# Merge stage of the second branch: DRAM accumulation replaced by an SBUF load and a Vector add, second-gate loads moved to another queue, and the C12 copy and its weighing moved earlier

A Trainium2 kernel in raw Bass, reviewed for correctness before it was run.

## The reference

~~~python
import jax
import jax.numpy as jnp
from jax import lax
import numpy as np
D_MODEL = 2048
BATCH = 1
SEQ = 512
DEPTH = 1
N_META = 16
POOL_GROUPS = 4
POOL_WINDOWS = (2, 4, 8, 16)
POOL_WIDTH = D_MODEL // 2
POOL_GROUP_DIM = POOL_WIDTH // POOL_GROUPS
DN_HEADS = 16
DN_HEAD_DIM = 128
DN_WIDTH = DN_HEADS * DN_HEAD_DIM
CONV_WIDTH = 4
CHUNK = 64
NORM_EPS = 1e-6
IN_SPLIT_SIZES = (POOL_WIDTH, POOL_WIDTH, DN_WIDTH, DN_WIDTH, DN_WIDTH, DN_WIDTH, DN_HEADS, DN_HEADS, D_MODEL, D_MODEL)
IN_COLS = 2 * POOL_WIDTH + 4 * DN_WIDTH + 2 * DN_HEADS + 2 * D_MODEL
kernel_name = "hybrid_pool_gated_deltanet_block"
def rmsnorm(x, w):
    xf = x.astype(jnp.float32)
    y = xf * lax.rsqrt(jnp.mean(xf * xf, axis=-1, keepdims=True) + NORM_EPS)
    return (y * w.astype(jnp.float32)).astype(x.dtype)
def l2norm(x):
    return x * lax.rsqrt(jnp.sum(x * x, axis=-1, keepdims=True) + NORM_EPS)
def causal_multiscale_pool(u, mix_w, scale):
    Bsz, L, _ = u.shape
    uf = u.astype(jnp.float32)
    csum = jnp.concatenate([jnp.zeros((Bsz, 1, POOL_WIDTH), jnp.float32), jnp.cumsum(uf, axis=1)], axis=1)
    t = jnp.arange(1, L + 1)
    pooled = []
    for gi, w in enumerate(POOL_WINDOWS):
        c = csum[..., gi * POOL_GROUP_DIM:(gi + 1) * POOL_GROUP_DIM]
        lag = jnp.pad(c, ((0, 0), (w, 0), (0, 0)))[:, :L + 1]
        cnt = jnp.minimum(t, w).astype(jnp.float32)[None, :, None]
        pooled.append((c[:, 1:] - lag[:, 1:]) / cnt)
    pooled = jnp.concatenate(pooled, axis=-1) - uf
    pooled = pooled.reshape(Bsz, L, POOL_GROUPS, POOL_GROUP_DIM)
    mixed = jnp.einsum('blgc,gcd->blgd', pooled, mix_w.astype(jnp.float32)).reshape(Bsz, L, POOL_WIDTH)
    return mixed * scale.astype(jnp.float32)
def causal_depthwise_conv_silu(x, w):
    K = w.shape[0]
    L = x.shape[1]
    xp = jnp.pad(x, ((0, 0), (K - 1, 0), (0, 0)))
    y = xp[:, K - 1:K - 1 + L] * w[K - 1]
    for kk in range(K - 1):
        y = y + xp[:, kk:kk + L] * w[kk]
    return jax.nn.silu(y)
def chunk_gated_delta_rule(q, k, v, beta, g):
    Bsz, Lp, H, Dk = q.shape
    Dv = v.shape[-1]
    N = Lp // CHUNK
    def to_chunks(t):
        return jnp.moveaxis(t.reshape((Bsz, N, CHUNK) + t.shape[2:]), 3, 1)
    q, k, v, beta, g = to_chunks(q), to_chunks(k), to_chunks(v), to_chunks(beta), to_chunks(g)
    gcum = jnp.cumsum(g, axis=-1)
    causal = jnp.tril(jnp.ones((CHUNK, CHUNK), bool))
    strict = jnp.tril(jnp.ones((CHUNK, CHUNK), bool), -1)
    diff = gcum[..., :, None] - gcum[..., None, :]
    decay = jnp.where(causal, jnp.exp(jnp.where(causal, diff, 0.0)), 0.0)
    k_beta = k * beta[..., None]
    v_beta = v * beta[..., None]
    lmat = jnp.where(strict, jnp.einsum('bhncd,bhnsd->bhncs', k_beta, k) * decay, 0.0)
    eye = jnp.eye(CHUNK, dtype=jnp.float32)
    tmat = lax.linalg.triangular_solve(eye + lmat, jnp.broadcast_to(eye, lmat.shape), left_side=True, lower=True)
    u_c = jnp.einsum('bhncs,bhnsd->bhncd', tmat, v_beta)
    w_c = jnp.einsum('bhncs,bhnsd->bhncd', tmat, k_beta * jnp.exp(gcum)[..., None])
    qk = jnp.where(causal, jnp.einsum('bhncd,bhnsd->bhncs', q, k) * decay, 0.0)
    q_dec = q * jnp.exp(gcum)[..., None]
    k_dec = k * jnp.exp(gcum[..., -1:] - gcum)[..., None]
    g_last = jnp.exp(gcum[..., -1])
    def step(S, xs):
        u_i, w_i, q_i, k_i, qk_i, gl_i = xs
        v_new = u_i - jnp.einsum('bhcd,bhde->bhce', w_i, S)
        o_i = jnp.einsum('bhcd,bhde->bhce', q_i, S) + jnp.einsum('bhcs,bhse->bhce', qk_i, v_new)
        S = S * gl_i[..., None, None] + jnp.einsum('bhcd,bhce->bhde', k_i, v_new)
        return S, o_i
    xs = tuple(jnp.moveaxis(t, 2, 0) for t in (u_c, w_c, q_dec, k_dec, qk, g_last))
    S0 = jnp.zeros((Bsz, H, Dk, Dv), jnp.float32)
    _, o = lax.scan(step, S0, xs)
    o = jnp.transpose(o, (1, 0, 3, 2, 4))
    return o.reshape(Bsz, Lp, H, Dv)
def gated_deltanet_branch(q, k, v, z, b, a, conv_w, A_log, dt_bias, norm_w):
    Bsz, L, _ = q.shape
    qkv = causal_depthwise_conv_silu(jnp.concatenate([q, k, v], axis=-1), conv_w)
    q, k, v = jnp.split(qkv.astype(jnp.float32), 3, axis=-1)
    heads = lambda t: t.reshape(Bsz, L, DN_HEADS, DN_HEAD_DIM)
    q = l2norm(heads(q)) * (DN_HEAD_DIM ** -0.5)
    k = l2norm(heads(k))
    v = heads(v)
    beta = jax.nn.sigmoid(b.astype(jnp.float32))
    g = -jnp.exp(A_log.astype(jnp.float32)) * jax.nn.softplus(a.astype(jnp.float32) + dt_bias.astype(jnp.float32))
    pad = (-N_META) % CHUNK
    front = lambda t: jnp.pad(t, ((0, 0), (pad, 0)) + ((0, 0),) * (t.ndim - 2))
    o = chunk_gated_delta_rule(front(q), front(k), front(v), front(beta), front(g))[:, pad:]
    o = rmsnorm(o, norm_w) * jax.nn.silu(heads(z.astype(jnp.float32)))
    return o.reshape(Bsz, L, DN_WIDTH)
def hybrid_layer(h, norm_w, w_in, conv_w, A_log, dt_bias, pool_mix, pool_scale, dn_norm_w, w_pool_out, w_dn_out, w_o):
    xn = rmsnorm(h, norm_w)
    proj = xn @ w_in
    splits = np.cumsum(IN_SPLIT_SIZES[:-1]).tolist()
    u_pool, z_pool, q, k, v, z_dn, b, a, gate_pool, gate_dn = jnp.split(proj, splits, axis=-1)
    y_pool = (causal_multiscale_pool(u_pool, pool_mix, pool_scale) * jax.nn.silu(z_pool.astype(jnp.float32))).astype(h.dtype)
    y_dn = gated_deltanet_branch(q, k, v, z_dn, b, a, conv_w, A_log, dt_bias, dn_norm_w).astype(h.dtype)
    merged = jax.nn.sigmoid(gate_pool) * (y_pool @ w_pool_out) + jax.nn.sigmoid(gate_dn) * (y_dn @ w_dn_out)
    return h + merged @ w_o
def setup_inputs(seed: int = 0) -> dict:
    key = jax.random.key(seed)
    ks = jax.random.split(key, 14)
    nrm = jax.random.normal
    x = nrm(ks[0], (BATCH, SEQ, D_MODEL), jnp.float32)
    meta_tokens = nrm(ks[1], (N_META, D_MODEL), jnp.float32)
    norm_w = 1.0 + 0.02 * nrm(ks[2], (DEPTH, D_MODEL), jnp.float32)
    w_in = nrm(ks[3], (DEPTH, D_MODEL, IN_COLS), jnp.float32) * D_MODEL ** -0.5
    conv_w = nrm(ks[4], (DEPTH, CONV_WIDTH, 3 * DN_WIDTH), jnp.float32) * CONV_WIDTH ** -0.5
    A_log = jnp.log(jax.random.uniform(ks[5], (DEPTH, DN_HEADS), jnp.float32, minval=1.0, maxval=16.0))
    dt = jnp.exp(jax.random.uniform(ks[6], (DEPTH, DN_HEADS), jnp.float32, minval=float(np.log(1e-3)), maxval=float(np.log(1e-1))))
    dt_bias = dt + jnp.log(-jnp.expm1(-dt))
    pool_mix = nrm(ks[7], (DEPTH, POOL_GROUPS, POOL_GROUP_DIM, POOL_GROUP_DIM), jnp.float32) * POOL_GROUP_DIM ** -0.5
    pool_scale = 1.0 + 0.02 * nrm(ks[8], (DEPTH, POOL_WIDTH), jnp.float32)
    dn_norm_w = 1.0 + 0.02 * nrm(ks[9], (DEPTH, DN_HEAD_DIM), jnp.float32)
    w_pool_out = nrm(ks[10], (DEPTH, POOL_WIDTH, D_MODEL), jnp.float32) * POOL_WIDTH ** -0.5
    w_dn_out = nrm(ks[11], (DEPTH, DN_WIDTH, D_MODEL), jnp.float32) * DN_WIDTH ** -0.5
    w_o = nrm(ks[12], (DEPTH, D_MODEL, D_MODEL), jnp.float32) * D_MODEL ** -0.5
    final_norm_w = 1.0 + 0.02 * nrm(ks[13], (D_MODEL,), jnp.float32)
    return {"x": x, "meta_tokens": meta_tokens, "norm_w": norm_w, "w_in": w_in, "conv_w": conv_w,
            "A_log": A_log, "dt_bias": dt_bias, "pool_mix": pool_mix, "pool_scale": pool_scale,
            "dn_norm_w": dn_norm_w, "w_pool_out": w_pool_out, "w_dn_out": w_dn_out, "w_o": w_o,
            "final_norm_w": final_norm_w}
def reference(x, meta_tokens, norm_w, w_in, conv_w, A_log, dt_bias, pool_mix, pool_scale, dn_norm_w, w_pool_out, w_dn_out, w_o, final_norm_w):
    Bsz = x.shape[0]
    meta = jnp.broadcast_to(meta_tokens.astype(x.dtype)[None], (Bsz, N_META, D_MODEL))
    h = jnp.concatenate([meta, x], axis=1)
    for i in range(DEPTH):
        h = hybrid_layer(h, norm_w[i], w_in[i], conv_w[i], A_log[i], dt_bias[i], pool_mix[i], pool_scale[i],
                         dn_norm_w[i], w_pool_out[i], w_dn_out[i], w_o[i])
    return rmsnorm(h[:, N_META:], final_norm_w)
_drawn_inputs = setup_inputs
def setup_inputs(seed=0):
    import zlib
    import numpy as np
    out = dict(_drawn_inputs(seed))
    spreads = {}
    factors = {'norm_w': 4.377, 'pool_scale': 8.0, 'dn_norm_w': 8.0, 'final_norm_w': 2.777}
    for name, (base, spread) in spreads.items():
        noise = np.random.default_rng([zlib.crc32(name.encode()), seed]).standard_normal(out[name].shape)
        drawn = base * np.exp(spread * noise) if base else spread * noise
        out[name] = jnp.asarray(drawn.astype(out[name].dtype))
    for name, factor in factors.items():
        out[name] = (out[name] * factor).astype(out[name].dtype)
    return out
~~~

## The kernel before

This version passed the check below.

Parts that the change does not touch are left out, as marked.

~~~python
from contextlib import ExitStack
import concourse.bass as bass
from concourse import mybir
F32 = mybir.dt.float32
F32R = mybir.dt.float32r
ALU = mybir.AluOpType
ACT = mybir.ActivationFunctionType
AX_X = mybir.AxisListType.X
P = 128
D = 2048
SEQ = 512
META = 16
T = SEQ + META
HALF = SEQ // 2
MH = META // 2
TH = HALF + MH
KT = D // P
KH = KT // 2
PW = 1024
GROUPS = 4
GD = PW // GROUPS
WINDOWS = (2, 4, 8, 16)
HEADS = 16
PAIRS = HEADS // 2
HD = 128
DNW = HEADS * HD
TAPS = 4
C = 128
NCH = SEQ // C
SLOTS = 2 * NCH
XC = SLOTS * C
XCM = XC + 2 * META
BS = 16
NB = C // BS
NBLK = SLOTS * NB + 2
BROW = BS * C + BS
LOWC = 64
EPS = 1e-6
NEG = -3.0e4
COL_U, COL_ZP = 0, PW
COL_Q, COL_K, COL_V, COL_Z = 2 * PW, 2 * PW + DNW, 2 * PW + 2 * DNW, 2 * PW + 3 * DNW
COL_BA = 2 * PW + 4 * DNW
COL_GATE = COL_BA + 2 * HEADS
CW = 256
UK = 8
CB = 512
NCB = D // CB
NEXT = 0
ORDER = (7, 6, 2, 5, 4, 3, NEXT)
ORDER_LAST = (7, 6, 2, 5, 4, 3)
ORDER_EARLY = (7, 6, 2, 5, 4, NEXT, 3)
ORDER_ALONE = (NEXT,)
EIGHT_FIRST = ("eight products, its own P1 first",)
EIGHT_SECOND = ("eight products, B22 first",)
EIGHT = ("eight products",)
REST = ((4, 1, "b"), (4, 5, "c"), (5, 1, "b"), (5, 5, "c"), (6, 3, "c"), (6, 2, "b"), (7, 3, "c"), (7, 2, "b"),
# ... lines 57 to 72 left out
AHEAD = 4
RINGS = 5
HK = KH // 2
CP_PAIR0 = 2 * GROUPS
CP_GATE0 = CP_PAIR0 + 4 * PAIRS
NGATE = 2 * D // CW
TABLES_AT = 2
NCP = CP_GATE0 + NGATE
PRE = NCP
DN0 = PRE + 1
END = DN0 + D // CW
RA, RB, RE, RF = range(4)
# ... lines 85 to 109 left out
def finished(b):
    return b - (b > PRE)
def base_of(b):
    return counted(b, "chunk")
ALL_CHUNKS = base_of(NCP)
ALL_SPLITS = counted(NCP, "split")
# ... lines 116 to 129 left out
CI = 0
CUP = CI + P
CEPS = CUP + C
CODD = CEPS + 1
NCONST = CODD + 1
CU, CONES = NCONST, NCONST + P
CSEL = CONES + P
CZERO = CSEL + P
NZERO = -(-NBLK * BROW // P)
NCOLS = CZERO + NZERO
NTILE_CONV = 3 * HEADS
ROW_NORM, ROW_PS, ROW_DN = 2 * NTILE_CONV, 2 * NTILE_CONV + KT, 2 * NTILE_CONV + KT + PW // P
NROW_A, NROW_B = ROW_DN + 1, 2 * NTILE_CONV
BETA, GCUM, NEG_EG, EG, EDEC, GL = range(6)
NKIND = 6
NSLOT = SLOTS + 2
# ... lines 146 to 162 left out
def build(nc, x, meta_tokens, norm_w, w_in, conv_w, A_log, dt_bias, pool_mix, pool_scale, dn_norm_w,
          w_pool_out, w_dn_out, w_o, final_norm_w, consts, out):
    gates_d = nc.dram_tensor("gates_scratch", (2 * D, SEQ), F32, kind="Internal").ap()
    y_d = nc.dram_tensor("branch_scratch", (PW + DNW, SEQ), F32, kind="Internal").ap()
    g_d = nc.dram_tensor("gate_sum_scratch", (PAIRS, NSLOT, C), F32, kind="Internal").ap()
    head_d = nc.dram_tensor("head_scratch", (PAIRS, 8, P, T), F32, kind="Internal").ap()
    gram_d = nc.dram_tensor("gram_scratch", (P, NZERO), F32, kind="Internal").ap()
    pool_d = nc.dram_tensor("pool_out_scratch", (D, SEQ), F32, kind="Internal").ap()
    inv_d = [nc.dram_tensor(f"inverse_scratch{i}", (P, NZERO), F32, kind="Internal").ap() for i in range(2)]
    outer = ExitStack()
    with outer:
        def tensors(stack):
            def sb(name, shape, dt=F32):
                return stack.enter_context(nc.sbuf_tensor(name, shape, dt))
            return sb
        def sem(name):
            return outer.enter_context(nc.semaphore(name))
# ... lines 180 to 190 left out
        XA = KH * TH
        DW = 12288
        X_AT = DW
        RAW_AT = X_AT + 14 * XA
        RING_AT = RAW_AT + 4 * KH * P
        SNAP_AT = RING_AT + RINGS * 2 * HK * P
        class Layout:
            def __init__(self):
                self.stack, self.at = ExitStack(), 0
            def tensor(self, name, shape, dt=F32):
# ... lines 201 to 204 left out
                return self.stack.enter_context(nc.sbuf_tensor(name, [P] + list(shape), dt))
            def skip_to(self, column):
                assert column >= self.at, (column, self.at)
                if column > self.at:
                    self.tensor(f"skip{self.stack_id}_{self.at}", [column - self.at])
            def close(self):
                self.stack.close()
        def layout(number):
            made = Layout()
            made.stack_id = number
# ... lines 215 to 237 left out
        XPLACE = (1, 7, 6, 4, 2, 5, 3)
# ... lines 239 to 318 left out
        unit_raw = [part.rearrange("p s k c -> p (s k c)").rearrange("p (k c) -> p k c", c=CW) for part in (raw[:, 0:2, :, :], raw[:, 2:4, :, :])]
        unit_raw += [uraw[:, :, :]]
        lay = layout(5)
        merged = lay.tensor("merged", [KT, SEQ])
        g1 = lay.tensor("g1", [2, 2, SEQ])
        mh_first = lay.tensor("mh_first", [4, SEQ], F32R)
        lay.close()
        def set_at(product_of):
            return X_AT + 2 * XA * XPLACE.index(product_of)
        lay = layout(7)
        xsum = {}
        for product_of in XPLACE:
            if product_of > 3:
                lay.skip_to(set_at(product_of) + XA)
                xsum[product_of] = lay.tensor(f"xsum{product_of}", [KH, TH])
        lay.close()
        lay = layout(6)
        ml = lay.tensor("ml", [KT, SEQ], F32R)
        mh_last = lay.tensor("mh_last", [4, SEQ], F32R)
# ... lines 338 to 352 left out
        CW_SETS = (6, 2, 5, 4)
# ... lines 354 to 360 left out
        pj = [outer.enter_context(nc.psum_tensor(f"pj{i}", [P, 2, 512], F32)) for i in range(2)]
        pg = [outer.enter_context(nc.psum_tensor(f"pg{i}", [P, 512], F32)) for i in range(3)]
        pt = outer.enter_context(nc.psum_tensor("pt", [P, 512], F32))
# ... lines 364 to 403 left out
        st_mm, st_upd, qkv_mm, o_inter, o_ready = sem("st_mm"), sem("st_upd"), sem("qkv_mm"), sem("o_inter"), sem("o_ready")
        o_ssq, o_var, o_sqrt, o_rstd, o_fac = sem("o_ssq"), sem("o_var"), sem("o_sqrt"), sem("o_rstd"), sem("o_fac")
        o_scaled, o_tr, y_ready, y_stored = sem("o_scaled"), sem("o_tr"), sem("y_ready"), sem("y_stored")
        pe_gate = sem("pe_gate")
        yraw_loaded = sem("yraw_loaded")
        g0_loaded = [sem(f"g0_loaded{i}") for i in range(3)]
        unit_done, unit_stored = sem("unit_done"), sem("unit_stored")
        yd_loaded = [sem("yd_loaded0"), sem("yd_loaded1")]
        g1_loaded = [sem("g1_loaded0"), sem("g1_loaded1")]
        mg_step, mg_done = sem("mg_step"), [sem("mg_done0"), sem("mg_done1")]
        m_hi, m_lo = sem("m_hi"), sem("m_lo")
        w_hi, w_lo, w_used, c_done, res_done = sem("w_hi"), sem("w_lo"), sem("w_used"), sem("c_done"), sem("res_done")
        res_loaded, fnw_loaded, c_ssq = sem("res_loaded"), sem("fnw_loaded"), sem("c_ssq")
        weighed, scaled_low, scaled_high = sem("weighed"), sem("scaled_low"), sem("scaled_high")
        fin_sum, fin_sqrt, fin_rstd, out_stored = sem("fin_sum"), sem("fin_sqrt"), sem("fin_rstd"), sem("out_stored")
        TILE_ROWS = [META] + [P] * 4
        def slot(t, i):
            return t[:, i * C:(i + 1) * C]
        def head(t, h):
# ... lines 423 to 435 left out
        NSTEP = 2
        Q0 = W0 + 7
        TOK_ROUNDS = {G0: [("k", i) for i in range(0, 4)], G0 + 1: [("k", i) for i in range(4, 8)],
# ... lines 439 to 441 left out
        TOK_STEPS = sorted(TOK_ROUNDS)
        TOK_COPIES = {m + (V0 <= m < Q0): m for m in TOK_STEPS}
        META_TOK, ALL_TOK = 2 * SLOTS + 4, 3 * SLOTS + 4
# ... lines 445 to 447 left out
        QUARTERS = [slice(32 * b, 32 * b + 32) for b in range(4)]
        PAIRED = [(QUARTERS[0], QUARTERS[1]), (QUARTERS[2], QUARTERS[3])]
# ... lines 450 to 460 left out
        NUNIT = D // P
        SET_SUMS = ((7, "f12", "f22"), (6, "x7", "f11"), (5, "f12", "f11"), (4, "x6", "f21"))
        SET_SPLITS = (1, 2, 3, 7, 6, 5, 4)
        STAGE = len(SET_SUMS) + len(SET_SPLITS)
        STEPS_AT, STEPS = 2, 4
        C_SPLITS = (6, 7, 8, 9)
# ... lines 467 to 469 left out
        Y_HI, Y_LO = 14, 12
        SET_HI, SET_LO, SET_SUM = Y_HI + UK, Y_LO + UK, 8
        C_SPLIT, C_USED, C_LOADED = 2 * NUNIT, NUNIT, (48, 64, 16, 0)
# ... lines 473 to 481 left out
        def set_steps(n):
            first = STEPS * (n - STEPS_AT)
            return [(s // STAGE, s % STAGE) for s in range(first, first + STEPS) if 0 <= s < 4 * STAGE]
        def unit_buffer(n):
            return 2 if n < 2 else n // 2 % 2
        def unit_ring(n):
            return (2, 0)[n % 2]
        def unit_gate(n):
            return (n + 2) % 3
        def m_ready(k):
            return mg_done[k // 2 % 2], 32 * (k // 4 + 1)
        def c0_of(kind):
            return {"u": 0, "k": 0, "v": 0, "q": 4}.get(kind, MH)
        POOL_KINDS, PAIR_KINDS, GATE_KINDS = ("u", "zp"), ("k", "q", "v", "z"), ("gate", "gate")
        PAIR_HOOKS = 28 * len(PAIR_KINDS)
        def delta_step(h):
            return h // 2 if h % 2 == 0 else None
        def table_step(h):
            return next((m for m in range(16) if 7 * m // 4 == h), None)
        def snapped(b, which):
# ... lines 502 to 543 left out
        def _(sp):
# ... lines 545 to 557 left out
            for slot, quarter in ((RA, 11), (RE, 12), (RB, 21), (RF, 22)):
                load_raw(slot, quarter, COL_U)
            sp.dma_start(wba[:, 0:KT, :], w_in[0, :, COL_BA:COL_GATE].rearrange("(k p) c -> p k c", p=P)).then_inc(ba_loaded, 16)
            sp.dma_start(sums[:, :, :], consts[:, CU:CU + 3 * P].rearrange("p (i c) -> p i c", i=3)).then_inc(ba_loaded, 16)
            sp.dma_start(al[:, 0, :], A_log.broadcast_to([P, HEADS])).then_inc(ba_loaded, 16)
            sp.dma_start(al[:, 1, :], dt_bias.broadcast_to([P, HEADS])).then_inc(ba_loaded, 16)
            def load_kq(d):
                for c in range(2):
                    sp.wait_ge(head_stored[c], 64 * d + 32)
                sp.wait_ge(pe_chunk, base_of(CP_PAIR0 + 4 * d + 3))
                sp.dma_start(kq[:, :, :, :].rearrange("p a h t -> p (a h) t"),
                             head_d[bass.ds(d, 1), 0:4, :, :].rearrange("d a p t -> p (d a) t")).then_inc(kq_loaded, 16)
# ... lines 570 to 647 left out
            load_unit(3)
            sp.wait_ge(x_lo, SET_LO + 3)
            load_stage(2)
            sp.wait_ge(w_lo, 12)
            load_unit(4)
            sp.wait_ge(x_lo, SET_LO + len(SET_SPLITS) + 3)
            load_stage(3)
            for jp in range(5, NUNIT // 2):
                sp.wait_ge(w_lo, 4 * jp - 4)
                load_unit(jp)
            for units, pieces in ((NUNIT - 2, ((RA, 11), (buffer_of(DN0, DN0 % 2, 7), 21))),
                                  (NUNIT, ((RF, 22), (buffer_of(DN0, DN0 % 2, 2), 12)))):
                sp.wait_ge(w_lo, 2 * units)
                for slot, quarter in pieces:
                    load_raw(slot, quarter, 0, w_dn_out)
            for b in range(DN0, END - 1):
                block_loads(b, b % 2, (b + 1 - DN0) * CW, None, w_dn_out)
            def load_c(u):
                if u < 4:
                    sp.wait_ge(pe_chunk, base_of(END - 1) + 2 * (u // 2))
                else:
                    sp.wait_ge(w_lo, C_SPLIT + 4 * (u - 4) + 4)
                blk, part = u // 4, u % 4
                sp.dma_start(rawc[u % 4],
                             w_o[0, part * 4 * P:(part + 1) * 4 * P, blk * CB:(blk + 1) * CB].rearrange("(k p) c -> p k c", p=P)
                             ).then_inc(w_loaded[u % 4], 16)
            for u in range(4):
                load_c(u)
            sp.wait_ge(pe_chunk, base_of(END))
            x_rows = x[0].rearrange("(n p) d -> p n d", p=P)
            for i in range(2):
                sp.dma_start(res[:, :, i * 1024:(i + 1) * 1024], x_rows[:, :, i * 1024:(i + 1) * 1024]).then_inc(res_loaded, 16)
            sp.wait_ge(add_done, counted(END, "add"))
            sp.dma_start(fnw[:, :], final_norm_w.unsqueeze(0).broadcast_to([P, D])).then_inc(fnw_loaded, 16)
            for u in range(4, 4 * NCB):
                load_c(u)
            for n in range(4):
                sp.wait_ge(scaled_low, n + 1)
                sp.dma_start(out[0, n * P:(n + 1) * P, 0:1024], res[:, n, 0:1024]).then_inc(out_stored, 16)
                sp.wait_ge(scaled_high, 2 * n + 2)
                sp.dma_start(out[0, n * P:(n + 1) * P, 1024:D], res[:, n, 1024:D]).then_inc(out_stored, 16)
            sp.wait_ge(out_stored, 16 * 8)
        @block.tensor
        def _(pe):
            def product(dst, lhs, rhs, start, stop):
                return pe.matmul(dst, lhs, rhs, start=start, stop=stop)
            def eight_products(b, par, kind, kind_next, hook):
# ... lines 695 to 700 left out
                for chunk, (at_split, factor, bank) in enumerate(plan):
# ... lines 702 to 713 left out
                    if is_first(b) and chunk < 8:
                        if factor == 1:
                            pe.wait_ge(x_lo_pool, 1 + half)
                        else:
                            pe.wait_ge(x_lo, {3: 1, 2: 3, 5: 5}[factor] + half)
                    pe.wait_ge(lo_done, splits(b) + at_split + 1)
                    for k in range(HK):
# ... lines 721 to 725 left out
                        if k == HK - 1:
                            mm.then_inc(pe_chunk, 1)
                        if k % 2 == 1:
                            hook(2 * chunk + k // 2)
            def block_products(b, par, kind, kind_next, hook):
# ... lines 731 to 734 left out
                for i, what in enumerate(order):
# ... lines 736 to 752 left out
                    for h in range(2):
                        chunk = 2 * i + h
                        slot = ring_slot(b, chunk)
                        if b == 2 and what in (7, 6, 4):
                            pe.wait_ge(x_lo, {7: 7, 6: 9, 4: 11}[what] + h)
                        pe.wait_ge(lo_done, splits(b) + chunk + 1)
                        for k in range(HK):
# ... lines 760 to 764 left out
                            if k == HK - 1:
                                mm.then_inc(pe_chunk, 1)
                            if k % 2 == 1:
                                hook(2 * chunk + k // 2)
# ... lines 769 to 1003 left out
            pe.wait_ge(y_ready, 2 * PAIRS)
            pe.wait_ge(x_lo, Y_LO + UK)
            unit_banks = [pg[0], pg[1], pg[2], pt]
            for n in range(NUNIT):
# ... lines 1008 to 1017 left out
            def tile_terms(blk, kt, n):
# ... lines 1019 to 1021 left out
                return mm
            pe.wait_ge(unit_done, NUNIT)
            for blk in range(NCB - 1):
                if blk == 1:
                    pe.wait_ge(add_done, counted(END, "add"))
                    pe.wait_ge(last_done, finished(END))
                if blk > 1:
                    pe.wait_ge(res_done, 4 * (blk - 1))
                for kt in range(KT):
                    if blk == 0:
                        pe.wait_ge(m_lo, kt + 1)
                    pe.wait_ge(w_lo, C_SPLIT + KT * blk + kt + 1)
                    for n in range(4):
                        mm = tile_terms(blk, kt, n)
                    mm.then_inc(w_used, 1)
            for n in range(4):
                pe.wait_ge(res_done, 4 * (NCB - 3) + n + 1)
                for kt in range(KT):
                    if n == 0:
                        pe.wait_ge(w_lo, C_SPLIT + KT * (NCB - 1) + kt + 1)
                    mm = tile_terms(NCB - 1, kt, n)
                mm.then_inc(c_done, 1)
        @block.scalar
        def _(act):
            def copy(dst, src):
                return act.activation(dst, src, ACT.Copy)
            def split_hi(of, par, at):
                what, half = piece(of, at)
                if (of, at) in ((PRE, 0), (DN0, 0), (DN0, 1), (DN0, 2)):
                    act.wait_ge(w_used, NUNIT - 1 if ring_slot(of, at) in (2, 3) else NUNIT)
                elif of == PRE:
                    act.wait_ge(pe_chunk, ALL_CHUNKS)
                else:
                    need(act, pe_chunk, ring_free(of, at))
# ... lines 1056 to 1079 left out
            def block_acts(b, par, kind, kind_next, event, hook):
                order, base = order_of(b), base_of(b)
                early = order.index(NEXT) < len(order) - 1 if NEXT in order else False
                for t in range(2 * len(order)):
# ... lines 1084 to 1107 left out
                    hook(2 * t + 1)
            def last_to_time(b, par, kind, dst):
                act.wait_ge(pe_chunk, last_added(b))
                for part, cols in placed(kind, not eight(b), dst):
                    ins = copy(part, bank_a[par][:, cols])
                ins.then_inc(last_done, 1)
            def last_squashed(b, par, dst, function, made):
                half = HALF * (not eight(b))
                act.wait_ge(add_done, added(b, "C12" if eight(b) else "C11"))
                act.wait_ge(pe_chunk, last_added(b))
                act.activation(dst[:, half:half + HALF], bank_a[par][:, MH:TH], function).then_inc(last_done, 1)
                act.activation(dst[:, HALF - half:SEQ - half], dst[:, HALF - half:SEQ - half], function).then_inc(made, 1)
# ... lines 1120 to 1140 left out
            def x_hi_part(what, half, source):
                rows = slice(HK * half, HK * (half + 1))
                copy(xh[what][:, rows, :], source[:, rows, :]).then_inc(x_hi, 1)
            act.wait_ge(x_rstd, 5)
            act.activation(xt[4], xt[4], ACT.Copy, scale=stat[:, 2, 4:5]).then_inc(x_scaled_last, 1)
# ... lines 1146 to 1159 left out
            x_hi_part(5, 0, fd)
            act.wait_ge(pe_chunk, 2)
            copy(snap[:, 0, :], bank_a[0][:, 0:TH]).then_inc(snap_done, 1)
            act.wait_ge(x_sum, 2)
# ... lines 1164 to 1194 left out
            def pool_blocks(g):
                for z in range(2):
                    b = 2 * g + z
                    def event(t, z=z, b=b):
                        if g == 0:
                            x_his(b, t)
                        if b == 0 and t == 8:
                            act.wait_ge(x_lo, 6)
                            last_to_time(0, 0, "u", ub[:, 0, :])
                        if z == 0 and t == 0 and g > 0:
# ... lines 1205 to 1239 left out
            def delta(d, m):
# ... lines 1241 to 1245 left out
                if m in TOK_COPIES:
# ... lines 1247 to 1249 left out
                    if TOK_ROUNDS[own][0] == ("v", 0):
                        wait(norm_sqrt, 1, 1)
                        wait(mq_ready, 3, 3)
                    wait(tok_tr, len(TOK_STEPS), TOK_STEPS.index(own) + 1)
                    for i, (what, at) in enumerate(TOK_ROUNDS[own]):
                        src = pt[:, i * P:(i + 1) * P]
# ... lines 1256 to 1395 left out
            def gate_store(i, c):
                act.wait_ge(gate_sig, 2 * i + 2 - c)
                act.dma_start(gates_d[bass.ds((2 * i + c) * P, P), :], stg[:, c, 0:SEQ]).then_inc(gate_stored[c], 16)
            def gate_tail(b, par, t):
                if t == 0:
# ... lines 1401 to 1433 left out
            def unit_split(n, half):
                if half == 0:
# ... lines 1436 to 1439 left out
                    else:
                        act.wait_ge(pe_chunk, ALL_CHUNKS - 3 if n == 0 else ALL_CHUNKS)
                own = unit_raw[unit_buffer(n)][:, HK * half:HK * (half + 1), P * (n % 2):P * (n % 2 + 1)]
                copy(wh[:, unit_ring(n) + half, :, :], own).then_inc(w_hi, 1)
            def set_split(q, i):
# ... lines 1445 to 1447 left out
                if what > 3:
                    act.wait_ge(x_sum, SET_SUM + len(SET_SUMS) * q + 1 + [made for made, one, two in SET_SUMS].index(what))
                copy(set_rows(xh[what], q), set_own(what, q)).then_inc(x_hi, 1)
            def into_units(t):
# ... lines 1452 to 1470 left out
            def split_c(blk, kt):
                if kt % 4 == 0:
                    act.wait_ge(w_loaded[kt // 4], C_LOADED[kt // 4] + 16 * blk + 16)
                if blk > 0:
                    act.wait_ge(w_used, C_USED + KT * (blk - 1) + kt + 1)
                else:
                    act.wait_ge(pe_chunk, base_of(END - 1) + after(ORDER_LAST, CW_SETS[kt // 4]))
                copy(cwh[kt], rawc[kt // 4][:, kt % 4, :]).then_inc(w_hi, 1)
            def m_split(k):
                act.wait_ge(*m_ready(k))
                if 4 <= k < 12:
                    act.wait_ge(pe_chunk, base_of(END))
                copy(mhs[k], merged[:, k, :]).then_inc(m_hi, 1)
            for b in range(DN0, END):
                def branch(t, b=b):
                    j = b - DN0
                    if t == 0 and j > 0:
                        last_to_time(b - 1, 1 - b % 2, "gate", merged[:, 2 * j - 2, :])
                    if t in (4, 6) and j in (4, 5):
                        m_split(2 * (j - 4) + t // 2 - 2)
                    if b == END - 1 and t in C_SPLITS:
                        split_c(0, C_SPLITS.index(t))
                block_acts(b, b % 2, "gate", "gate", branch, no_hook)
            last_to_time(END - 1, (END - 1) % 2, "gate", merged[:, KT - 2, :])
            def squares(blk, n):
                act.wait_ge(res_done, 4 * blk + n + 1)
                act.activation(cbanks[blk % 2][n], res[:, n, blk * CB:(blk + 1) * CB], ACT.Square,
                               accum_out=ssp[:, n, blk:blk + 1]).then_inc(c_ssq, 1)
            for kt in range(4, KT):
# ... lines 1500 to 1516 left out
        def _(dve):
            tt = dve.tensor_tensor
            def split_lo(of, par, at):
# ... lines 1520 to 1522 left out
                if (of, at) == (PRE, 1):
                    dve.wait_ge(unit_stored, 16 * NUNIT - 32)
                tt(wl[:, slot, :, :], raw[:, buffer_of(of, par, what), HK * half:HK * (half + 1), :], wh[:, slot, :, :].bitcast(F32),
                   ALU.subtract).then_inc(lo_done, 1)
# ... lines 1527 to 1547 left out
            def c21(b, kind, dst):
                order = order_of(b)
                dve.wait_ge(snap_done, snapped(b, "s2"))
                dve.wait_ge(pe_chunk, base_of(b) + max(after(order, 4), after(order, 6)))
                for part, cols in placed(kind, 0, dst):
                    ins = tt(part, bank_b[:, cols], snap[:, 2, cols], ALU.subtract)
                ins.then_inc(add_done, 1)
            def c22(b, par, kind, dst):
                dve.wait_ge(snap_done, snapped(b, "s4"))
                dve.wait_ge(pe_chunk, base_of(b) + after(order_of(b), 5))
                for part, cols in placed(kind, 1, dst):
                    ins = tt(part, snap[:, 3, cols], bank_a[par][:, cols], ALU.subtract)
                ins.then_inc(add_done, 1)
            def c11(b, par, kind, dst):
                dve.wait_ge(snap_done, snapped(b, "s1"))
                dve.wait_ge(pe_chunk, base_of(b) + after(order_of(b), 2))
                for part, cols in placed(kind, 0, dst):
                    ins = tt(part, snap[:, par, cols], bank_c[:, cols], ALU.add)
                ins.then_inc(add_done, 1)
            def eight_steps(b, par, kind, dst, free, event, hook, early):
# ... lines 1568 to 1572 left out
                for t in range(chunks(b)):
                    early(t)
                    if t == 14 + late:
                        free(1)
                        dve.wait_ge(snap_done, snapped(b, "half"))
                        dve.wait_ge(pe_chunk, base_of(b) + 13 + late)
                        half_sum(snap[:, 3], bank_c, 1, dst[1])
                        dve.wait_ge(pe_chunk, base_of(b) + 14 + late)
                        for part, cols in placed(kind, 0, dst[1]):
                            ins = dve.tensor_copy(part, bank_b[:, cols])
# ... lines 1583 to 1589 left out
                    if t == 8 + late:
                        free(0)
                        dve.wait_ge(snap_done, snapped(b, "s1"))
                        dve.wait_ge(pe_chunk, base_of(b) + 6 + late)
                        half_sum(snap[:, par], bank_a[1 - par], 1, dst[0])
                    event(t)
# ... lines 1596 to 1643 left out
            def x_total(dst, one, two, op, half):
                rows = slice(HK * half, HK * (half + 1))
                tt(dst[:, rows, :], one[:, rows, :], two[:, rows, :], op).then_inc(x_sum, 1)
            def x_lo_part(what, half, source, high):
                rows = slice(HK * half, HK * (half + 1))
                dve.wait_ge(x_hi, high)
                tt(xl[what][:, rows, :], source[:, rows, :], xh[what][:, rows, :].bitcast(F32), ALU.subtract).then_inc(x_lo, 1)
            for i in range(5):
                r = TILE_ROWS[i]
# ... lines 1653 to 1682 left out
            def x_sums(b, t):
# ... lines 1684 to 1692 left out
                if b == 1 and t in (2, 3):
                    dve.wait_ge(x_sum, 5 + t - 2)
                    dve.wait_ge(x_lo, 3 + t - 2)
                    x_total(f21, f11, f21, ALU.add, t - 2)
                if b == 1 and t in (5, 6):
# ... lines 1698 to 1700 left out
            def ba_split():
                dve.wait_ge(ba_loaded, 64)
                tt(wba[:, KT:3 * KH, :], wba[:, 0:KH, :], wba[:, KH:KT, :], ALU.add).then_inc(ba_sum, 1)
                dve.wait_ge(ba_zero, 1)
                def parity(t, e, low):
# ... lines 1706 to 1997 left out
            def y_low(b, t):
                if y_part(b, t) is not None:
                    k = y_part(b, t)
                    dve.wait_ge(x_hi, Y_HI + k + 1)
                    tt(yl[:, k, :], yraw[:, k, :], yh[:, k, :].bitcast(F32), ALU.subtract).then_inc(x_lo, 1)
            for i in range(2, NGATE // 2 - 1):
                for k in range(2):
# ... lines 2005 to 2011 left out
            def unit_weighed(n):
                dve.wait_ge(g0_loaded[unit_gate(n)], 16 * (n // 3) + 16)
                dve.wait_ge(w_used, n + 1)
                gate = g0[unit_gate(n)]
                tt(gate, gate, (pg[0], pg[1], pg[2], pt)[n % 4][:, :], ALU.mult).then_inc(unit_done, 1)
            def set_step(q, step):
                if step < len(SET_SUMS):
                    what, one, two = SET_SUMS[step]
                    if step == 0:
                        dve.wait_ge(yd_loaded[q % 2], 32 * (q // 2) + 32)
                    if one[0] == "x":
                        dve.wait_ge(x_sum, SET_SUM + len(SET_SUMS) * q + step)
                    op = ALU.add if what == 4 else ALU.subtract
                    if what == 4:
                        dve.wait_ge(x_sum, SET_SUM + len(SET_SUMS) * q + 2)
                    tt(set_own(what, q), set_source(one, q), set_source(two, q), op).then_inc(x_sum, 1)
                else:
                    i = step - len(SET_SUMS)
                    what = SET_SPLITS[i]
                    dve.wait_ge(x_hi, SET_HI + len(SET_SPLITS) * q + i + 1)
                    tt(set_rows(xl[what], q), set_own(what, q), set_rows(xh[what], q).bitcast(F32), ALU.subtract).then_inc(x_lo, 1)
            def into_units(t):
                if t == 10:
                    for half in range(2):
                        unit_low(0, half)
            gate_block(NCP - 1, 1, into_units, no_hook)
            dve.wait_ge(pe_chunk, ALL_CHUNKS)
            for n in range(NUNIT):
                if n < NUNIT - 1:
# ... lines 2041 to 2055 left out
            split_lo(DN0, DN0 % 2, 2)
            def weighed_by_gate(j, c):
                if c == 1:
                    dve.wait_ge(g1_loaded[j % 2], 32 * (j // 2) + 32)
                    dve.wait_ge(add_done, added(DN0 + j, "second"))
                else:
                    dve.wait_ge(add_done, added(DN0 + j, "C11"))
                    dve.wait_ge(last_done, finished(DN0 + j) + 1)
                tile = merged[:, 2 * j + c, :]
                tt(tile, tile, g1[:, j % 2, c, :], ALU.mult).then_inc(mg_step, 1)
            def split_c(blk, kt):
                dve.wait_ge(w_hi, C_SPLIT + KT * blk + kt + 1)
                tt(cwl[kt], rawc[kt // 4][:, kt % 4, :], cwh[kt].bitcast(F32), ALU.subtract).then_inc(w_lo, 1)
            def m_low(k):
                dve.wait_ge(m_hi, k + 1)
                tt(ml[:, k, :], merged[:, k, :], mhs[k].bitcast(F32), ALU.subtract).then_inc(m_lo, 1)
            def no_wait(c):
                return None
            for b in range(DN0, END):
                def branch(t, b=b):
                    j = b - DN0
                    if t == 1 and j > 0:
                        weighed_by_gate(j - 1, 0)
                    if t == 10:
                        weighed_by_gate(j, 1)
                    if t in (4, 6) and j in (4, 5):
                        m_low(2 * (j - 4) + t // 2 - 2)
                    if b == END - 1 and t in C_SPLITS:
                        split_c(0, C_SPLITS.index(t))
                block_steps(b, b % 2, "gate", [merged[:, 2 * (b - DN0) + c, :] for c in range(2)], no_wait, branch, no_hook)
            weighed_by_gate(END - 1 - DN0, 0)
            def residual(blk, n):
                if blk < NCB - 1:
                    dve.wait_ge(w_used, C_USED + KT * (blk + 1))
                else:
                    dve.wait_ge(c_done, n + 1)
                dve.wait_ge(res_loaded, 32)
                part = res[:, n, blk * CB:(blk + 1) * CB]
                tt(part, part, cbanks[blk % 2][n], ALU.add).then_inc(res_done, 1)
            def weigh(blk, n):
                dve.wait_ge(c_ssq, 4 * blk + n + 1)
                dve.wait_ge(fnw_loaded, 16)
                cols = slice(blk * CB, (blk + 1) * CB)
                tt(res[:, n, cols], res[:, n, cols], fnw[:, cols], ALU.mult).then_inc(weighed, 1)
            for kt in range(4, KT):
                split_c(0, kt)
                m_low(kt)
            for blk in range(1, NCB):
                for kt in range(KT):
                    split_c(blk, kt)
                for n in range(4):
                    residual(blk - 1, n)
                for n in range(4):
                    weigh(blk - 1, n)
            last = slice((NCB - 1) * CB, D)
            for n in range(4):
# ... lines 2112 to 2123 left out
        def _(pool):
# ... lines 2125 to 2137 left out
            mix_load(0)
            pool.wait_ge(x_lo, 12)
            pool.memset(wb[:, :, :].bitcast(F32), 0.0).then_inc(ba_zero, 1)
            for i in range(2):
# ... lines 2142 to 2156 left out
            def row_addition(d):
                pool.wait_ge(guard_loaded, 32 * d + 32)
                pool.dma_start(dec[:, 0:XC], g_d[d:d + 1, 0:SLOTS, :].rearrange("a i c -> a (i c)").broadcast_to([P, XC]),
                               accum_op=ALU.add).then_inc(rowg_loaded, 16)
                pool.dma_start(tail(dec), g_d[d:d + 1, SLOTS:, 0:META].broadcast_to([META, 2, META]),
                               accum_op=ALU.add).then_inc(rowg_loaded, 16)
            def blocks_out(d):
                pool.wait_ge(mk_ready, d + 1)
# ... lines 2165 to 2180 left out
            def head_out(d):
                pool.wait_ge(y_ready, 2 * d + 2)
                pool.dma_start(y_d[PW + CW * d:PW + CW * (d + 1), :].rearrange("(h e) t -> e h t", e=P), zst).then_inc(y_stored, 16)
            branch_store(GROUPS - 1)
            pool.wait_ge(yp_stored, 16 * GROUPS)
# ... lines 2186 to 2191 left out
            for d in range(PAIRS):
                blocks_out(d)
                inverses_back(d)
                if d < PAIRS - 1:
                    guard_load(d + 1)
                    row_addition(d + 1)
                head_out(d)
            def gate_load(n):
                pool.dma_start(g0[unit_gate(n)], gates_d[n * P:(n + 1) * P, :]).then_inc(g0_loaded[unit_gate(n)], 16)
            def second_gates(j):
                for c in range(2):
                    pool.dma_start(g1[:, j % 2, c, :], gates_d[D + j * CW + c * P:D + j * CW + (c + 1) * P, :]).then_inc(g1_loaded[j % 2], 16)
            pool.wait_ge(pe_chunk, ALL_CHUNKS)
            pool.wait_ge(add_done, counted(NCP, "add"))
            for c in range(2):
                pool.wait_ge(gate_stored[c], 16 * NGATE)
            for n in range(3):
                gate_load(n)
            for n in range(NUNIT):
                pool.wait_ge(unit_done, n + 1)
                pool.dma_start(pool_d[n * P:(n + 1) * P, :], g0[unit_gate(n)]).then_inc(unit_stored, 16)
                pool.wait_ge(unit_stored, 16 * n + 16)
                if n + 3 < NUNIT:
                    gate_load(n + 3)
            pool.wait_ge(x_lo, SET_LO + 3 * len(SET_SPLITS))
            for j in range(2):
                second_gates(j)
            for j in range(D // CW):
                for step, c in enumerate((1, 0)):
                    pool.wait_ge(mg_step, 2 * j + step + 1)
                    if step == 0 and j > 1:
                        pool.wait_ge(mg_done[j % 2], 32 * (j // 2))
                    rows = slice(j * CW + c * P, j * CW + (c + 1) * P)
                    pool.dma_start(merged[:, 2 * j + c, :], pool_d[rows, :], accum_op=ALU.add).then_inc(mg_done[j % 2], 16)
                if j + 2 < D // CW:
                    second_gates(j + 2)
_INS = ["x", "meta_tokens", "norm_w", "w_in", "conv_w", "A_log", "dt_bias", "pool_mix", "pool_scale", "dn_norm_w",
        "w_pool_out", "w_dn_out", "w_o", "final_norm_w"]
def kernel(**inputs):
    import numpy as np
    import concourse.bacc as bacc
    from concourse.bass_utils import run_bass_kernel_spmd
    nc = bacc.Bacc("TRN2", target_bir_lowering=False, num_devices=1)
    arrays = {f"in_{n}": np.ascontiguousarray(inputs[n]) for n in _INS}
    arrays["in_consts"] = constants()
    args = [nc.dram_tensor(n, a.shape, mybir.dt.from_np(a.dtype), kind="ExternalInput").ap() for n, a in arrays.items()]
    out = nc.dram_tensor("out", (1, SEQ, D), F32, kind="ExternalOutput").ap()
# ... lines 2239 to 2241 left out
~~~

## The change

The pool branch was added into `merged` by sixteen accumulating DMAs on the GpSimd queue, each paying DMA latency between weighing and splitting. The new code loads the gated pool output into four SBUF buffers of four row tiles through the SP queue, and VectorE adds them with `m_whole`. The buffers reuse space that is idle, or whose contents are used up tile by tile as the high parts `mhs` are made. The second gates are issued from ScalarE, and the last quadrant of each block is copied and weighed within its own block.

~~~diff
--- before.py
+++ after.py
@@ -324,8 +324,16 @@
         mh_first = lay.tensor("mh_first", [4, SEQ], F32R)
         lay.close()
         def set_at(product_of):
             return X_AT + 2 * XA * XPLACE.index(product_of)
+        lay = layout(8)
+        lay.skip_to(KT * SEQ)
+        gated_last = lay.tensor("gated_last", [4, SEQ])
+        gated_first = lay.tensor("gated_first", [4, SEQ])
+        lay.skip_to(set_at(3))
+        gated_set = lay.tensor("gated_set", [2, 4, SEQ])
+        lay.close()
+        gated = [gated_first[:, :, :], gated_set[:, 0, :, :], gated_set[:, 1, :, :], gated_last[:, :, :]]
         lay = layout(7)
         xsum = {}
         for product_of in XPLACE:
             if product_of > 3:
@@ -409,9 +417,10 @@
         g0_loaded = [sem(f"g0_loaded{i}") for i in range(3)]
         unit_done, unit_stored = sem("unit_done"), sem("unit_stored")
         yd_loaded = [sem("yd_loaded0"), sem("yd_loaded1")]
         g1_loaded = [sem("g1_loaded0"), sem("g1_loaded1")]
-        mg_step, mg_done = sem("mg_step"), [sem("mg_done0"), sem("mg_done1")]
+        mg_step, mg_done = sem("mg_step"), sem("mg_done")
+        gated_loaded = [sem("gated_loaded0"), sem("gated_loaded1")]
         m_hi, m_lo = sem("m_hi"), sem("m_lo")
         w_hi, w_lo, w_used, c_done, res_done = sem("w_hi"), sem("w_lo"), sem("w_used"), sem("c_done"), sem("res_done")
         res_loaded, fnw_loaded, c_ssq = sem("res_loaded"), sem("fnw_loaded"), sem("c_ssq")
         weighed, scaled_low, scaled_high = sem("weighed"), sem("scaled_low"), sem("scaled_high")
@@ -487,10 +496,10 @@
         def unit_ring(n):
             return (2, 0)[n % 2]
         def unit_gate(n):
             return (n + 2) % 3
-        def m_ready(k):
-            return mg_done[k // 2 % 2], 32 * (k // 4 + 1)
+        def m_step(j, t):
+            return j - 2 if t == 5 and 2 <= j < 6 else None
         def c0_of(kind):
             return {"u": 0, "k": 0, "v": 0, "q": 4}.get(kind, MH)
         POOL_KINDS, PAIR_KINDS, GATE_KINDS = ("u", "zp"), ("k", "q", "v", "z"), ("gate", "gate")
         PAIR_HOOKS = 28 * len(PAIR_KINDS)
@@ -659,8 +668,14 @@
                                   (NUNIT, ((RF, 22), (buffer_of(DN0, DN0 % 2, 2), 12)))):
                 sp.wait_ge(w_lo, 2 * units)
                 for slot, quarter in pieces:
                     load_raw(slot, quarter, 0, w_dn_out)
+            def load_gated(i):
+                rows = pool_d[4 * P * i:4 * P * (i + 1), :].rearrange("(k p) t -> p k t", p=P)
+                sp.dma_start(gated[i], rows).then_inc(gated_loaded[i % 2], 16)
+            sp.wait_ge(x_lo, SET_LO + 4 * len(SET_SPLITS))
+            sp.wait_ge(unit_stored, 16 * NUNIT)
+            load_gated(0)
             for b in range(DN0, END - 1):
                 block_loads(b, b % 2, (b + 1 - DN0) * CW, None, w_dn_out)
             def load_c(u):
                 if u < 4:
@@ -673,13 +688,18 @@
                              ).then_inc(w_loaded[u % 4], 16)
             for u in range(4):
                 load_c(u)
             sp.wait_ge(pe_chunk, base_of(END))
+            for i in range(1, 3):
+                load_gated(i)
             x_rows = x[0].rearrange("(n p) d -> p n d", p=P)
             for i in range(2):
                 sp.dma_start(res[:, :, i * 1024:(i + 1) * 1024], x_rows[:, :, i * 1024:(i + 1) * 1024]).then_inc(res_loaded, 16)
             sp.wait_ge(add_done, counted(END, "add"))
             sp.dma_start(fnw[:, :], final_norm_w.unsqueeze(0).broadcast_to([P, D])).then_inc(fnw_loaded, 16)
+            sp.wait_ge(mg_step, KT)
+            sp.wait_ge(mg_done, 8)
+            load_gated(3)
             for u in range(4, 4 * NCB):
                 load_c(u)
             for n in range(4):
                 sp.wait_ge(scaled_low, n + 1)
@@ -1476,19 +1496,28 @@
                 else:
                     act.wait_ge(pe_chunk, base_of(END - 1) + after(ORDER_LAST, CW_SETS[kt // 4]))
                 copy(cwh[kt], rawc[kt // 4][:, kt % 4, :]).then_inc(w_hi, 1)
             def m_split(k):
-                act.wait_ge(*m_ready(k))
-                if 4 <= k < 12:
-                    act.wait_ge(pe_chunk, base_of(END))
+                act.wait_ge(mg_done, k + 1)
                 copy(mhs[k], merged[:, k, :]).then_inc(m_hi, 1)
+            def second_gates(j):
+                if j > 1:
+                    act.wait_ge(mg_step, 2 * j - 2)
+                else:
+                    act.wait_ge(x_lo, SET_LO + 3 * len(SET_SPLITS))
+                for c in range(2):
+                    act.dma_start(g1[:, j % 2, c, :], gates_d[D + j * CW + c * P:D + j * CW + (c + 1) * P, :]).then_inc(g1_loaded[j % 2], 16)
+            for j in range(2):
+                second_gates(j)
             for b in range(DN0, END):
                 def branch(t, b=b):
                     j = b - DN0
-                    if t == 0 and j > 0:
-                        last_to_time(b - 1, 1 - b % 2, "gate", merged[:, 2 * j - 2, :])
-                    if t in (4, 6) and j in (4, 5):
-                        m_split(2 * (j - 4) + t // 2 - 2)
+                    if t == 12:
+                        last_to_time(b, b % 2, "gate", merged[:, 2 * j, :])
+                    if t == 10 and 0 < j < END - 1 - DN0:
+                        second_gates(j + 1)
+                    if m_step(j, t) is not None:
+                        m_split(m_step(j, t))
                     if b == END - 1 and t in C_SPLITS:
                         split_c(0, C_SPLITS.index(t))
                 block_acts(b, b % 2, "gate", "gate", branch, no_hook)
             last_to_time(END - 1, (END - 1) % 2, "gate", merged[:, KT - 2, :])
@@ -2065,22 +2094,27 @@
                 tt(tile, tile, g1[:, j % 2, c, :], ALU.mult).then_inc(mg_step, 1)
             def split_c(blk, kt):
                 dve.wait_ge(w_hi, C_SPLIT + KT * blk + kt + 1)
                 tt(cwl[kt], rawc[kt // 4][:, kt % 4, :], cwh[kt].bitcast(F32), ALU.subtract).then_inc(w_lo, 1)
+            def m_whole(k):
+                dve.wait_ge(gated_loaded[k // 4 % 2], 16 * (k // 8) + 16)
+                dve.wait_ge(mg_step, 2 * (k // 2) + (1 if k % 2 == 1 else 2))
+                tt(merged[:, k, :], merged[:, k, :], gated[k // 4][:, k % 4, :], ALU.add).then_inc(mg_done, 1)
             def m_low(k):
                 dve.wait_ge(m_hi, k + 1)
                 tt(ml[:, k, :], merged[:, k, :], mhs[k].bitcast(F32), ALU.subtract).then_inc(m_lo, 1)
             def no_wait(c):
                 return None
             for b in range(DN0, END):
                 def branch(t, b=b):
                     j = b - DN0
-                    if t == 1 and j > 0:
-                        weighed_by_gate(j - 1, 0)
+                    if t == 13:
+                        weighed_by_gate(j, 0)
                     if t == 10:
                         weighed_by_gate(j, 1)
-                    if t in (4, 6) and j in (4, 5):
-                        m_low(2 * (j - 4) + t // 2 - 2)
+                    if m_step(j, t) is not None:
+                        m_whole(m_step(j, t))
+                        m_low(m_step(j, t))
                     if b == END - 1 and t in C_SPLITS:
                         split_c(0, C_SPLITS.index(t))
                 block_steps(b, b % 2, "gate", [merged[:, 2 * (b - DN0) + c, :] for c in range(2)], no_wait, branch, no_hook)
             weighed_by_gate(END - 1 - DN0, 0)
@@ -2098,8 +2132,9 @@
                 cols = slice(blk * CB, (blk + 1) * CB)
                 tt(res[:, n, cols], res[:, n, cols], fnw[:, cols], ALU.mult).then_inc(weighed, 1)
             for kt in range(4, KT):
                 split_c(0, kt)
+                m_whole(kt)
                 m_low(kt)
             for blk in range(1, NCB):
                 for kt in range(KT):
                     split_c(blk, kt)
@@ -2197,11 +2232,8 @@
                     row_addition(d + 1)
                 head_out(d)
             def gate_load(n):
                 pool.dma_start(g0[unit_gate(n)], gates_d[n * P:(n + 1) * P, :]).then_inc(g0_loaded[unit_gate(n)], 16)
-            def second_gates(j):
-                for c in range(2):
-                    pool.dma_start(g1[:, j % 2, c, :], gates_d[D + j * CW + c * P:D + j * CW + (c + 1) * P, :]).then_inc(g1_loaded[j % 2], 16)
             pool.wait_ge(pe_chunk, ALL_CHUNKS)
             pool.wait_ge(add_done, counted(NCP, "add"))
             for c in range(2):
                 pool.wait_ge(gate_stored[c], 16 * NGATE)
@@ -2212,20 +2244,8 @@
                 pool.dma_start(pool_d[n * P:(n + 1) * P, :], g0[unit_gate(n)]).then_inc(unit_stored, 16)
                 pool.wait_ge(unit_stored, 16 * n + 16)
                 if n + 3 < NUNIT:
                     gate_load(n + 3)
-            pool.wait_ge(x_lo, SET_LO + 3 * len(SET_SPLITS))
-            for j in range(2):
-                second_gates(j)
-            for j in range(D // CW):
-                for step, c in enumerate((1, 0)):
-                    pool.wait_ge(mg_step, 2 * j + step + 1)
-                    if step == 0 and j > 1:
-                        pool.wait_ge(mg_done[j % 2], 32 * (j // 2))
-                    rows = slice(j * CW + c * P, j * CW + (c + 1) * P)
-                    pool.dma_start(merged[:, 2 * j + c, :], pool_d[rows, :], accum_op=ALU.add).then_inc(mg_done[j % 2], 16)
-                if j + 2 < D // CW:
-                    second_gates(j + 2)
 _INS = ["x", "meta_tokens", "norm_w", "w_in", "conv_w", "A_log", "dt_bias", "pool_mix", "pool_scale", "dn_norm_w",
         "w_pool_out", "w_dn_out", "w_o", "final_norm_w"]
 def kernel(**inputs):
     import numpy as np
~~~

## The check

The check is the build for the chip, then a run in the instruction-level simulator with its race detector on. The run must end, and the outputs must be finite and agree with the reference within bounds. The ways it can end:

A. it passes
B. a data race: two accesses to the same memory (SBUF, PSUM or DRAM) that nothing orders, a PSUM bank conflict among them
C. a semaphore race: a wait that different increments can meet, or an increment or clear that is not ordered with a wait and can change what the wait sees
D. deadlock or hang: instructions wait on each other for ever, whether the build finds the cycle, the simulator stops, or the run times out
E. NaN or inf turns up in an output or on the way
F. wrong values: finite, but they differ from the reference by more than the check allows
G. a read of memory that was never written or still holds another tile's data, or an access out of bounds
H. the build refuses the kernel: no space, an operand or instruction that the hardware rules do not allow, or a check of the builder such as low-precision accumulation
I. the chip stops the program with an error

## The review, before the run

**Overlays, the main risk.** Layout 5 places `merged` at 0..8192, `g1` at 8192..10240 and `mh_first` at 10240..12288. In layout 8, `gated_last` lands on `g1` and `gated_first` on `mh_first`. `gated_set` takes 4096 of the 4224 columns of product 3's set.
- `gated_first`: its load waits for `x_lo >= SET_LO + 4 * len(SET_SPLITS)` and for `unit_stored >= 16 * NUNIT`. All staging reads, and all unit matmuls and stores, are then over.
- `gated_first[k]` against `mh_first[k]`: `m_whole(k)` reads the tile and raises `mg_done`, and `m_split(k)` waits for `mg_done >= k + 1`. Equal offsets make this safe.
- `gated_set`: SP issues loads 1 and 2 after `pe_chunk >= base_of(END)`, so PE has finished with set 3. The wait dropped from `m_split` for k in 4..11 is still implied by load, then `m_whole`, then `mg_done`.
- `gated_last`: SP waits for `mg_step >= KT`, so all 16 reads of `g1` are finished.
- The `mhs[4..11]` placement is not shown. If those tiles started at `xh[3]` and `xl[3]` separately, tiles 8..11 would sit 64 columns off `gated_set`, and `mhs[8]` would clobber tile 9. The removed wait on END and the matching 4096 columns suggest one contiguous block at set 3.

**Semaphore counts.**
- `gated_loaded[0]` gets 16 from load 0 and 32 after load 2. `gated_loaded[1]` gets 16 from load 1 and 32 after load 3. The wait `16 * (k // 8) + 16` asks 16, 16, 32, 32 for the four groups.
- Load 2 follows the last block's chunks, whose splits follow `m_whole(3)` on VectorE. Load 3 follows `mg_done >= 8`. So the two loads of one semaphore are never in flight together.
- `mg_step` rises by c=1, then c=0. Odd k waits for `2*(k//2)+1` and even k for +2, which is right.
- `g1_loaded[1]` reaches 128 for j=7. `second_gates(j+1)` covers 2..7, and `mg_step >= 2j` proves that the older user of that half has finished.

**Lost ordering on `gates_d`.** ScalarE does not wait for `gate_stored` before `second_gates`. GpSimd still waits for it before the first `gate_load`. VectorE waits for `g0_loaded` in `unit_weighed`. The 21st set split comes at step 32, around unit 10, so ScalarE's `x_lo` wait carries the order.

**Block lengths.** ORDER has 14 chunks, so `t == 12` and `t == 13` occur. The final block uses ORDER_LAST with 12, so neither fires there, and the calls after the loops cover it exactly once. `last_done` still counts one per block. ScalarE at t=12 waits for product 3, whose splits were issued at least four steps earlier. VectorE at t=13 waits for that copy and for C11, which depends only on product 2.

**PSUM.** The earlier `last_to_time` reads `bank_a[par]` while NEXT fills `bank_a[1 - par]`. C22, the VectorE reader of that bank, precedes product 3.

**Deadlock.**
- At t=5 the engines wait on each other: `m_split` for `mg_done`, `m_low` for `m_hi`. This closes a cycle only if VectorE's split precedes its event while ScalarE's follows its own. `eight_steps` shows `event(t)` after the sums, which suggests events come after splits, likely on both engines.
- After the loop VectorE runs `split_c`, `m_whole`, `m_low`. ScalarE must also split w_o before `m_split(kt)`. Its loop body is hidden, but the old VectorE order suggests a mirrored one.
- SP's new wait before `block_loads` follows the loading of all four DN0 quarters, so units and PRE do not need what it holds back.
- Load 3 waits for `m_whole(7)`, which needs only loads already issued.

**Numerics.** The addends and fp32 are unchanged. Both SBUF inputs start at partition 0, as the Trainium skill's VectorE page advises.

The least trusted place is the mutual wait at t=5 and in the post-loop `kt` sequence, then the hidden `mhs` offsets.

A 0.78, B 0.06, C 0.02, D 0.07, E 0.01, F 0.04, G 0.01, H 0.01, I 0.00.

Forecast: A.

## The result

The version passed the check. It also gave the right result on a Trainium2 chip.

## An earlier try

An earlier version of this change failed with a semaphore race:

~~~text
SemaphoreRace: DVE (I-26960) waits for semaphore $238 gated_loaded1 >= 16, which can be met by SP (I-759) (incremented it to 16) and also by SP (I-762) (incremented it to 32): on hardware the wait may pass after either.
~~~

From that version to this one:

~~~diff
--- before.py
+++ after.py
@@ -685,25 +685,26 @@
                 blk, part = u // 4, u % 4
                 sp.dma_start(rawc[u % 4],
                              w_o[0, part * 4 * P:(part + 1) * 4 * P, blk * CB:(blk + 1) * CB].rearrange("(k p) c -> p k c", p=P)
                              ).then_inc(w_loaded[u % 4], 16)
             for u in range(4):
                 load_c(u)
             sp.wait_ge(pe_chunk, base_of(END))
             for i in range(1, 3):
                 load_gated(i)
-            sp.wait_ge(mg_step, KT)
-            load_gated(3)
             x_rows = x[0].rearrange("(n p) d -> p n d", p=P)
             for i in range(2):
                 sp.dma_start(res[:, :, i * 1024:(i + 1) * 1024], x_rows[:, :, i * 1024:(i + 1) * 1024]).then_inc(res_loaded, 16)
             sp.wait_ge(add_done, counted(END, "add"))
             sp.dma_start(fnw[:, :], final_norm_w.unsqueeze(0).broadcast_to([P, D])).then_inc(fnw_loaded, 16)
+            sp.wait_ge(mg_step, KT)
+            sp.wait_ge(mg_done, 8)
+            load_gated(3)
             for u in range(4, 4 * NCB):
                 load_c(u)
             for n in range(4):
                 sp.wait_ge(scaled_low, n + 1)
                 sp.dma_start(out[0, n * P:(n + 1) * P, 0:1024], res[:, n, 0:1024]).then_inc(out_stored, 16)
                 sp.wait_ge(scaled_high, 2 * n + 2)
                 sp.dma_start(out[0, n * P:(n + 1) * P, 1024:D], res[:, n, 1024:D]).then_inc(out_stored, 16)
             sp.wait_ge(out_stored, 16 * 8)
         @block.tensor
~~~

## Why

**The shared load semaphore.** This is the place an earlier try decides. `gated_loaded[i % 2]` carries loads 0 and 2 on one semaphore, and loads 1 and 3 on the other. The earlier try issued load 3 after `sp.wait_ge(pe_chunk, base_of(END))` and `sp.wait_ge(mg_step, KT)`, with no wait on `mg_done`. `KT` is 16, and the 16th increment is `weighed_by_gate(END - 1 - DN0, 0)`, which VectorE runs before the `kt` loop that holds `m_whole(4)` to `m_whole(7)`. Those calls wait for `gated_loaded[1] >= 16`, so load 3 could raise the count before they had passed. The detector named the increments to 16 and to 32, which are loads 1 and 3. Which of the four waits it named is not settled.

The passing version adds `sp.wait_ge(mg_done, 8)` before load 3. `m_whole(7)` gives the eighth increment, so every wait for 16 has passed by then. `m_whole(12)` and later then wait for 16 * (12 // 8) + 16 = 32.

The other semaphore needs no new wait. `m_whole(3)` runs in VectorE's branch at j = 5, t = 5. Load 2 follows `sp.wait_ge(pe_chunk, base_of(END))`, and PE cannot reach that count before VectorE's later splits.

**Overlays.** By the printed sizes, `gated_first` covers `mh_first`, and `gated_last` covers both `g1` and `mh_last`.
- `m_whole(k)` reads a gated tile and raises `mg_done`. `m_split(k)` waits for `mg_done >= k + 1` before it writes the high part. Without that wait the split could take `merged` before the pool branch was added.
- Load 3 replaces `g1` only after all 16 readers, by `mg_step >= KT`.
- `gated_set` starts at 12288 + 12 * 2112 = 37632 and ends at 41728, below `RAW_AT` at 41856.
- If `mhs[8]` began 64 columns late, it would overwrite the start of tile 9 before `m_whole(9)` read it. The right output speaks against that.

**Gate loads on ScalarE.** `second_gates` for j = 0 and 1 waits only for `x_lo`. GpSimd waits for `gate_stored` in full before its first `gate_load`. That reaches VectorE through `g0_loaded`, and ScalarE through the later set splits.

**The earlier C12 copy.** `ORDER` gives 14 chunks, so t = 12 and 13 exist. `ORDER_LAST` gives 12, and the two calls after the loops serve the last block. A `c11` placed after t = 13 in VectorE's own order would have hung it in `weighed_by_gate`; the run ended.

**Mutual waits.** At t = 5 ScalarE waits for `mg_done` and VectorE for `m_hi`. VectorE's `m_whole` comes first and needs only a load already issued and its own earlier steps. Later, SP waits for `mg_done >= 8`; loads 1 and 2 and the first four `load_c` calls precede that wait in SP's order.

**Not settled.** Runs are shown for the failing order and the final order. No run is shown of a version with load 3 at its old place but with `mg_done` added, so whether the move below the `res` and `fnw` loads matters is open. By the code, `mg_done` is what removes the race.

## On a chip

The chip run gave the right result, so the simulator pass is confirmed for at least that run. One right run cannot show that every ordering has margin: the Trainium skill's page on DMA says that a semaphore shared by two DMAs in flight can reach its count before the first has fully landed. Here that rests on the code, where `mg_done >= 8` keeps load 3 behind every wait for 16.

## The review in hindsight

The forecast was right. The deciding step was "Load 3 follows `mg_done >= 8`", which names the very wait that separates this version from the one that failed.

Its conclusion, "So the two loads of one semaphore are never in flight together", holds here. In the earlier try, where SP had waited neither for load 1 nor on `mg_done`, a wait for 16 that VectorE had not yet reached could be met by either load. What closes the case is that all four waits for 16 have passed, which `mg_done >= 8` proves.

The overlay list put `gated_last` on `g1` alone. Layout 6 starts with `ml` and puts `mh_last` on the same columns, so the reuse by `mhs` needed the same argument as `mh_first`. The `mg_done >= k + 1` line covers it if `mhs[12]` to `mhs[15]` are the tiles of `mh_last` in order, which is not printed.

"C11, which depends only on product 2" also leaves out the `snap_done` wait in `c11`. Neither point changed the result.

## What to carry to other kernels

When several DMA loads share one semaphore with rising thresholds, check that, before the next load is issued, each wait for the lower count has passed or the issuing engine has waited, itself or through a chain of other engines' waits, for the earlier load. A wait on some other progress need not prove it, as `mg_step` here did not; look for a count that the last of the waiting instructions raises, or trace the chain that puts all of them first, as `pe_chunk` does for load 2. When accumulation moves from a DMA to a load and an add, list every tensor under the new buffer and find the semaphore that puts its last read before the next write.
